# A change to a kernel

A Trainium2 kernel in raw Bass. Each change is traced through the code before it is run; then its result is given, and at the end why.

## The inputs

From the reference program:

~~~python
D_MODEL = 1024
BATCH = 1
SEQ = 512
DEPTH = 2
N_A_LAYERS = DEPTH // 2
N_B_LAYERS = DEPTH - N_A_LAYERS
NORM_EPS = 1e-6
RWKV_HEAD = 64
RWKV_HEADS = D_MODEL // RWKV_HEAD
DECAY_LORA = max(32, int(round(1.8 * (D_MODEL ** 0.5) / 32)) * 32)
AAA_LORA = max(32, int(round(1.8 * (D_MODEL ** 0.5) / 32)) * 32)
GATE_LORA = max(32, int(round(0.6 * (D_MODEL ** 0.8) / 32)) * 32)
GN_EPS = RWKV_HEAD * 1e-5
N_SHIFT_MIX = 6
DIL_PATTERNS = ((128, 1), (512, 4), (2048, 16))
N_DIL_GROUPS = len(DIL_PATTERNS)
DIL_HEADS = 8
DIL_HEAD_DIM = 64
Q_WIDTH = N_DIL_GROUPS * DIL_HEADS * DIL_HEAD_DIM
ATTN_OUT_WIDTH = DIL_HEADS * DIL_HEAD_DIM
N_EXPERT_GROUPS = 4
EXPERTS_PER_GROUP = 4
N_EXPERTS = N_EXPERT_GROUPS * EXPERTS_PER_GROUP
TOP_K_INNER = 2
EXPERT_HIDDEN = D_MODEL // 2
kernel_name = "yoco_rwkv7_dilated_hmoe"
~~~

The reference program's inputs, by name, type and shape:

~~~text
x: float32 [1, 512, 1024]
norm_mix_g: float32 [2, 1024]
norm_ffn_g: float32 [2, 1024]
rwkv_mu: float32 [1, 6, 1024]
rwkv_w_r: float32 [1, 1024, 1024]
rwkv_w_k: float32 [1, 1024, 1024]
rwkv_w_v: float32 [1, 1024, 1024]
rwkv_w0: float32 [1, 1024]
rwkv_w1: float32 [1, 1024, 64]
rwkv_w2: float32 [1, 64, 1024]
rwkv_a0: float32 [1, 1024]
rwkv_a1: float32 [1, 1024, 64]
rwkv_a2: float32 [1, 64, 1024]
rwkv_g1: float32 [1, 1024, 160]
rwkv_g2: float32 [1, 160, 1024]
rwkv_k_k: float32 [1, 1024]
rwkv_k_a: float32 [1, 1024]
rwkv_r_k: float32 [1, 16, 64]
rwkv_ln_w: float32 [1, 1024]
rwkv_ln_b: float32 [1, 1024]
rwkv_w_o: float32 [1, 1024, 1024]
kv_norm_g: float32 [1024]
w_kv: float32 [1024, 3072]
attn_w_q: float32 [1, 1024, 1536]
attn_w_o: float32 [1, 512, 1024]
moe_w_grp: float32 [2, 1024, 4]
moe_b_grp: float32 [2, 4]
moe_w_exp: float32 [2, 1024, 16]
moe_b_exp: float32 [2, 16]
moe_w_gate: float32 [2, 16, 1024, 512]
moe_w_up: float32 [2, 16, 1024, 512]
moe_w_down: float32 [2, 16, 512, 1024]
final_norm_g: float32 [1024]
~~~

## The kernel

This version passes the check below. Parts that the changes do not touch are left out, as marked.

~~~python
import concourse.bass as bass
from concourse import mybir
from contextlib import ExitStack
fp32 = mybir.dt.float32
i32 = mybir.dt.int32
fp32r = mybir.dt.float32r
ALU = mybir.AluOpType
ACT = mybir.ActivationFunctionType
AX = mybir.AxisListType
P = 128
T = 512
D = 1024
J = T // P
KT = D // P
HD = 64
H = D // HD
LORA = 64
GLORA = 160
C = 64
NC = T // C
# ... lines 21 to 25 left out
class Chain:
    def __init__(self, eng, sem):
        self.eng, self.sem, self.base, self.n = eng, sem, 0, 0
# ... lines 29 to 32 left out
    def wait(self):
        self.eng.wait_ge(self.sem, self.base + self.n)
    def link(self, ins):
        self.inc(ins)
        self.wait()
    def enter(self, i, per):
        self.before, self.per = self.base + self.n, per
# ... lines 40 to 46 left out
        self.nc, self.stage, self.sems = nc, stage + "_", []
# ... lines 48 to 52 left out
    def sb(self, name, shape, dt=fp32):
        return self.enter_context(self.nc.sbuf_tensor(self.stage + name, shape, dt))
    def ps(self, name, shape, dt=fp32):
        return self.enter_context(self.nc.psum_tensor(self.stage + name, shape, dt))
    def sem(self, name):
        self.sems.append(self.nc.alloc_semaphore(self.stage + name))
        return self.sems[-1]
def rwkv_project(nc, io, g, rw):
    with Scope(nc, "project") as s:
# ... lines 62 to 70 left out
        flat = lambda t: t[:, :, :].rearrange("p a b -> p (a b)")
# ... lines 72 to 83 left out
        bank = g["bank"]
# ... lines 85 to 92 left out
        for name, _ in order:
# ... lines 94 to 98 left out
        block = s.enter_context(nc.Block())
        @block.sync
        def _(sp):
            sp.dma_start(xtok, io["x"].rearrange("b (j p) d -> p (b j) d", p=P)).then_inc(x_in, 16)
            rows = [(MU, io["rwkv_mu"].rearrange("a m (k c) -> (a m k) c", c=P)), (W0, io["rwkv_w0"].rearrange("a (k c) -> (a k) c", c=P)),
# ... lines 104 to 140 left out
        def _(pe):
            pe.wait_ge(par_in, 16 * 9)
            nc.tensor.transpose(bank[7][:, 0:P], parrow[:, :], g["ident"][:, :]).then_inc(par_tr, 1)
# ... lines 144 to 148 left out
                    last = nc.tensor.transpose(bank[kt][:, P * j:P * j + P], xhat[:, j, P * kt:P * kt + P], g["ident"][:, :])
# ... lines 150 to 259 left out
        def _(act):
            act.wait_ge(x_in, 16)
            for j in range(J):
                nc.scalar.activation(xx[:, 0:2, :].rearrange("p a b -> p (a b)"), xtok[:, j, :], ACT.Square, accum_out=ss[:, j:j + 1]).then_inc(sumsq, 1)
                act.wait_ge(sumsq, j + 1)
            nc.scalar.activation(ss[:, :], ss[:, :], ACT.Sqrt, scale=1.0 / D, bias=g["eps"][:, 0:1]).then_inc(rms, 1)
            act.wait_ge(par_ok, 1)
            for kt in range(0, KT, 2):
                act.wait_ge(tr, kt + 1)
                nc.scalar.activation(xT[:, kt, 1:T + 1], bank[kt][:, :], ACT.Copy, scale=g["par"][:, GMIX + kt:GMIX + kt + 1]).then_inc(ev_t, 1)
            for name, i, u in evacuate(act, "A"):
                if name == "k" and i == 1 or name == "r" and i == 1:
                    act.wait_ge(unit, start[name])
                move(act, "A", name, i, u).then_inc(ev_act, 1)
        @block.vector
        def _(dve):
            dve.wait_ge(par_tr, 1)
            nc.vector.tensor_copy(g["par"][:, :], bank[7][:, 0:P]).then_inc(par_ok, 1)
# ... lines 278 to 286 left out
                nc.vector.tensor_scalar(xT[:, kt, 1:T + 1], bank[kt][:, :], g["par"][:, GMIX + kt:GMIX + kt + 1], None, ALU.mult).then_inc(ev_t, 1)
# ... lines 288 to 296 left out
            for i, (name, mu) in enumerate(order):
# ... lines 298 to 300 left out
                for kt in range(KT):
                    nc.vector.scalar_tensor_tensor(out=xm[i % 2][:, kt, :], in0=xx[:, kt, :], scalar=g["par"][:, MU + KT * mu + kt:MU + KT * mu + kt + 1],
                                                   in1=xT[:, kt, 1:T + 1], op0=ALU.mult, op1=ALU.add).then_inc(mixed, 1)
# ... lines 304 to 306 left out
def rwkv_operands(nc, io, g, rw):
    with Scope(nc, "operands") as s:
        r, k, w, a, n, e1, e2, tmp = (rw[x] for x in ["r", "k", "w", "a", "n", "e1", "e2", "tmp"])
# ... lines 310 to 312 left out
        bank = g["bank"]
        small, n_ok, sq_ok, sum_ok, root_ok, cs_ok, ex_ok = map(s.sem, ["small", "n_ok", "sq_ok", "sum_ok", "root_ok", "cs_ok", "ex_ok"])
        rcp, nn_ok, rate_ok, k_ok, rk_ok, bonus_mm, order, exp_ok = map(s.sem, ["rcp", "nn_ok", "rate_ok", "k_ok", "rk_ok", "bonus_mm", "dve_order", "exp_ok"])
        block = s.enter_context(nc.Block())
        @block.vector
        def _(dve):
            ch = Chain(dve, order)
            par = g["par"]
# ... lines 321 to 323 left out
            nc.vector.tensor_scalar(omk[:, :], par[:, KA_:KA_ + KT], -1.0, 1.0, ALU.mult, ALU.add).then_inc(small, 1)
            for i in range(2):
                nc.vector.tensor_scalar(hsel[:, :, i], par[:, RK_:RK_ + KT], g["blockones"][:, HD * i:HD * i + 1], None, ALU.mult).then_inc(small, 1)
            for m in range(KT):
                nc.vector.tensor_scalar(n[:, m, :], k[:, m, :], par[:, KK_ + m:KK_ + m + 1], None, ALU.mult).then_inc(n_ok, 1)
            ch.wait()
            for m in range(KT):
                nc.vector.tensor_tensor_scan(e1[:, m, :], reset[:, :], w[:, m, :], 0.0, ALU.mult, ALU.add).then_inc(cs_ok, 1)
            for m in range(KT):
                dve.wait_ge(cs_ok, m + 1)
                nc.vector.tensor_tensor(w[:, m, :], e1[:, m, :], w[:, m, :], ALU.subtract).then_inc(ex_ok, 1)
            for m in range(KT):
# ... lines 336 to 338 left out
                nc.vector.tensor_tensor(n[:, m, :], n[:, m, :], e2[:, m, :], ALU.mult).then_inc(nn_ok, 1)
            dve.wait_ge(sum_ok, KT)
            dve.wait_ge(small, 3)
            for m in range(KT):
                nc.vector.tensor_scalar(tmp[:, m, :], a[:, m, :], par[:, KA_ + m:KA_ + m + 1], omk[:, m:m + 1], ALU.mult, ALU.add).then_inc(rate_ok, 1)
# ... lines 344 to 350 left out
            for m in range(KT):
                dve.wait_ge(nn_ok, m + 1)
                last = nc.vector.scalar_tensor_tensor(out=a[:, m, :], in0=n[:, m, :], scalar=-1.0, in1=a[:, m, :], op0=ALU.mult, op1=ALU.mult)
            dve.wait_ge(bonus_mm, 1)
            nc.vector.tensor_copy(g["bonus"][:, :, :], bank[0][:, 0:J * H].rearrange("p (j h) -> p j h", j=J))
            dve.wait_ge(exp_ok, 3)
            for i in range(2):
                nc.vector.tensor_copy(rw["pc"][:, :, KT * i:KT * i + KT].rearrange("p c m -> p m c"), e1[HD * i:HD * i + HD, :, C - 1:T:C])
        @block.scalar
        def _(act):
            for m in range(KT):
                act.wait_ge(n_ok, m + 1)
                nc.scalar.activation(tmp[:, m, :], n[:, m, :], ACT.Square).then_inc(sq_ok, 1)
            for m in range(KT):
                act.wait_ge(sum_ok, m + 1)
                nc.scalar.activation(e2[:, m, :], bank[m][:, :], ACT.Sqrt).then_inc(root_ok, 1)
            act.wait_ge(ex_ok, KT)
            nc.scalar.activation(w[:, :, :], w[:, :, :], ACT.Exp, scale=DECAY).then_inc(exp_ok, 1)
            act.wait_ge(nn_ok, KT)
            nc.scalar.activation(e2[:, :, :], e1[:, :, :], ACT.Exp, scale=-DECAY).then_inc(exp_ok, 1)
            act.wait_ge(exp_ok, 2)
            nc.scalar.activation(e1[:, :, :], e1[:, :, :], ACT.Exp, scale=DECAY).then_inc(exp_ok, 1)
        @block.tensor
        def _(pe):
            for m in range(KT):
                pe.wait_ge(sq_ok, m + 1)
                nc.tensor.matmul(bank[m][:, :], g["blockones"][:, :], tmp[:, m, :], start=True, stop=True).then_inc(sum_ok, 1)
            pe.wait_ge(root_ok, KT)
            pe.wait_ge(small, 3)
            for m in range(KT):
                pe.wait_ge(rk_ok, m + 1)
                for j in range(J):
# ... lines 383 to 409 stand in the diff
        @block.sync
        def _(sp):
            for x in ["v_in", "y_st"]:
                sp.sem_inc(sem[x], 1)
            with sp.Fori(0, NC) as c:
                wait = waiter(sp, c)
                wait("o2_done", 2, 0)
                src = io["v_dram"][bass.ds(c * C, C), :]
                sp.dma_start(sv[C:P, :, :].rearrange("p h v -> p (h v)"), src).then_inc(sem["v_in"], 16)
                sp.dma_start(zv[C:P, :, :].rearrange("p h v -> p (h v)"), src).then_inc(sem["v_in"], 16)
                wait("so_ev", 4, 4)
                sp.dma_start(io["y_dram"][bass.ds(c * C, C), :], ybuf[C:P, :, :].rearrange("p h v -> p (h v)")).then_inc(sem["y_st"], 16)
# ... lines 422 to 609 stand in the diff
    with Scope(nc, "finish") as s:
        big = lambda x: rw[x][:, :, :].rearrange("p a b -> p (a b)").rearrange("p (j d) -> p j d", j=J)
        y, v, gate, sq, zT = big("r"), big("k"), big("w"), big("a"), rw["n"]
        ring = [rw[x][:, :, :] for x in ["e1", "e2"]]
        lnw, lnb = (rw["tmp"][:, 2 * i:2 * i + 2, :].rearrange("p a b -> p (a b)") for i in range(2))
        mu = s.sb("mu", [P, J, H])
        var = s.sb("var", [P, J, H])
        bank = g["bank"]
# ... lines 618 to 621 left out
        wide = lambda t, j: t[:, j, :].rearrange("p (h x) -> p h x", x=1).to_broadcast([P, H, HD])
        split = lambda t, j: t[:, j, :].rearrange("p (h x) -> p h x", h=H)
        block = s.enter_context(nc.Block())
        @block.sync
        def _(sp):
            tiles = lambda d: d.rearrange("(p j) d -> p j d", j=J)
            sp.dma_start(y, tiles(io["y_dram"])).then_inc(y_in, 16)
            sp.dma_start(v, tiles(io["v_dram"])).then_inc(vg_in, 16)
            sp.dma_start(gate, tiles(io["g_dram"])).then_inc(vg_in, 16)
            sp.dma_start(lnw, io["rwkv_ln_w"].to_broadcast([P, D])).then_inc(ln_in, 16)
            sp.dma_start(lnb, io["rwkv_ln_b"].to_broadcast([P, D])).then_inc(ln_in, 16)
            for i in range(2):
                sp.dma_start(ring[i], io["rwkv_w_o"][0, :, 512 * i:512 * i + 512].rearrange("(k p) n -> p k n", p=P)).then_inc(wo_in, 16)
            sp.dma_start(h[:, :, :], tiles(io["x"][0])).then_inc(h_in, 16)
        @block.vector
        def _(dve):
            dve.wait_ge(y_in, 16)
            ch = Chain(dve, order)
            for j in range(J):
                nc.vector.tensor_reduce(out=mu[:, j, :], in_=split(y, j), axis=AX.X, op=ALU.add).then_inc(mu_ok, 1)
            for j in range(J):
                dve.wait_ge(mu_ok, j + 1)
                ch.link(nc.vector.tensor_scalar(mu[:, j, :], mu[:, j, :], 1.0 / HD, None, ALU.mult))
                nc.vector.tensor_tensor(split(y, j), split(y, j), wide(mu, j), ALU.subtract).then_inc(cent_ok, 1)
            dve.wait_ge(vg_in, 32)
            for j in range(J):
                ch.inc(nc.vector.tensor_tensor(split(v, j), split(v, j), wide(g["bonus"], j), ALU.mult))
            for j in range(J):
                dve.wait_ge(sq_ok, j + 1)
                nc.vector.tensor_reduce(out=var[:, j, :], in_=split(sq, j), axis=AX.X, op=ALU.add).then_inc(var_ok, 1)
# ... lines 652 to 662 left out
            for u in range(2 * J):
                dve.wait_ge(o_done, u + 1)
                hh = h[:, u // 2, 512 * (u % 2):512 * (u % 2) + 512]
                nc.vector.tensor_tensor(hh, bank[u][:, :], hh, ALU.add).then_inc(h_ok, 1)
        @block.gpsimd
        def _(pool):
            ch = Chain(pool, pool_order)
            pool.wait_ge(ln_in, 32)
            for j in range(J):
                pool.wait_ge(rstd_ok, j + 1)
                ch.link(nc.gpsimd.tensor_tensor(split(y, j), split(y, j), wide(var, j), ALU.mult))
                ch.link(nc.gpsimd.tensor_tensor(y[:, j, :], y[:, j, :], lnw, ALU.mult))
                nc.gpsimd.tensor_tensor(y[:, j, :], y[:, j, :], lnb, ALU.add).then_inc(normed, 1)
        @block.scalar
        def _(act):
            for j in range(J):
                act.wait_ge(cent_ok, j + 1)
                nc.scalar.activation(sq[:, j, :], y[:, j, :], ACT.Square).then_inc(sq_ok, 1)
            for j in range(J):
                act.wait_ge(var_ok, j + 1)
                nc.scalar.activation(var[:, j, :], var[:, j, :], ACT.Sqrt, scale=1.0 / HD, bias=g["eps"][:, 1:2]).then_inc(root_ok, 1)
            for kt in range(0, KT, 2):
                act.wait_ge(tr, kt + 1)
                nc.scalar.activation(zT[:, kt, :], bank[kt][:, :], ACT.Copy).then_inc(ev_a, 1)
        @block.tensor
        def _(pe):
            pe.wait_ge(z_ok, J)
            for kt in range(KT):
                for j in range(J):
                    last = nc.tensor.transpose(bank[kt][:, P * j:P * j + P], y[:, j, P * kt:P * kt + P], g["ident"][:, :])
                last.then_inc(tr, 1)
            pe.wait_ge(ev_a, KT // 2)
            pe.wait_ge(ev_d, KT // 2)
            pe.wait_ge(wo_in, 32)
            for u in range(2 * J):
                for kt in range(KT):
                    last = nc.tensor.matmul(bank[u][:, :], zT[:, kt, P * (u // 2):P * (u // 2) + P], ring[u % 2][:, kt, :], start=kt == 0, stop=kt == KT - 1)
                last.then_inc(o_done, 1)
def moe(nc, io, g, layer):
    h, bank = g["h"], g["bank"]
    NE, NG, EG = 16, 4, 4
# ... lines 704 to 706 left out
    with Scope(nc, f"moe{layer}") as s:
# ... lines 708 to 745 left out
        comb_ok, turn = s.sem("comb_ok"), s.sem("turn")
# ... lines 747 to 754 left out
        block = s.enter_context(nc.Block())
# ... lines 756 to 784 left out
                ins = nc.tensor.transpose(bank[kt // 4][:, P * (kt % 4):P * (kt % 4) + P], xg[:, P * kt:P * kt + P], g["ident"][:, :])
# ... lines 786 to 790 left out
                ins = nc.tensor.transpose(bank[4][:, P * kt:P * kt + P], hid[:, P * kt:P * kt + P], g["ident"][:, :])
# ... lines 792 to 859 left out
        def _(sp):
# ... lines 861 to 867 left out
            def load_round(e, x):
                first = isinstance(e, int) and e == 0
# ... lines 870 to 885 left out
        def _(pool):
# ... lines 887 to 924 left out
        def _(act):
# ... lines 926 to 943 left out
            def round_(e, x):
                first, last = (isinstance(e, int) and e == v for v in (0, NE - 1))
                todo = ([] if first else [piece(e, x, k) for k in (4, 5)]) + [piece(e + 1, 1 - x, k) for k in range(2 if last else 4)]
                hi = lambda: split_hi(act, main, *todo.pop(0))
# ... lines 948 to 981 left out
        def _(dve):
# ... lines 983 to 1002 left out
            gm, psum, m1, m2, top, dd = v4[0], v4[1], v4[2], v4[3], v4[4], v4[5]
# ... lines 1004 to 1026 left out
            flat = lambda t: t[:, :, :, :].rearrange("p j g e -> p j (g e)")
# ... lines 1028 to 1056 left out
            def round_(e, x):
                first, last = (isinstance(e, int) and e == v for v in (0, NE - 1))
                todo = ([] if first else [piece(e, x, k) for k in (4, 5)]) + [piece(e + 1, 1 - x, k) for k in range(2 if last else 4)]
                lo = lambda: split_lo(dve, main, *todo.pop(0)[:2])
# ... lines 1061 to 1082 left out
            for j in range(J):
                dve.wait_ge(comb_in[j], 32)
                for k in range(2):
                    src = (xn if k == 0 else xnT2)[:, j, :]
# ... lines 1087 to 1089 left out
        def _(pe):
# ... lines 1091 to 1094 left out
                    last = nc.tensor.transpose(bank[kt][:, P * j:P * j + P], xn[:, j, P * kt:P * kt + P], g["ident"][:, :])
# ... lines 1096 to 1107 left out
            nc.tensor.transpose(bank[2][:, 0:NE * J], tokrow[:, :], g["ident"][0:NE * J, 0:NE * J]).then_inc(tok_tr, 1)
            pe.wait_ge(idx_ok, 1)
            pe_tokens(pe, main, 0)
            def round_(e, x):
                first, last = (isinstance(e, int) and e == v for v in (0, NE - 1))
                k = iter(range(6))
                at = lambda: piece(e, x, next(k))[:2]
# ... lines 1115 to 1141 left out
def attention(nc, io, g):
    h, bank = g["h"], g["bank"]
    G, AH = 3, 8
# ... lines 1145 to 1147 left out
    with Scope(nc, "attn") as s:
# ... lines 1149 to 1158 left out
        mask = [s.sb("mask0", [P, J, T]), s.sb("mask1", [P, P]), s.sb("mask2", [P, P])]
# ... lines 1160 to 1167 left out
        pool_order, mask_ok, res_mm, m2_ok, s_done, sm_ok, max_ok, p_ok, t_done, pt_ok, o_done, o_ev = map(
# ... lines 1169 to 1175 left out
        block = s.enter_context(nc.Block())
# ... lines 1177 to 1182 left out
        def _(sp):
            def load(i, src, k, need):
                if need:
                    sp.wait_ge(unit, need)
                sp.dma_start(ring[i][:, :, :] if k == KT else ring[i][:, :, :].rearrange("p a b -> p (a b)").rearrange("p (a b) -> p a b", a=k),
                             src.rearrange("(k p) n -> p k n", p=P)).then_inc(slab_in[i], 16)
            for gi in range(G):
                for i, src in enumerate([io["w_kv"][:, W * gi:W * gi + W], io["attn_w_q"][0, :, W * gi:W * gi + W],
                                         io["w_kv"][:, W * (G + gi):W * (G + gi) + W]]):
                    load(i, src, KT, 12 * (gi - 1) + 4 * (i + 1) if gi else 0)
            load(0, io["attn_w_o"][0], W // P, 12 * (G - 1) + 4)
        @block.gpsimd
        def _(pool):
# ... lines 1196 to 1212 left out
        def _(act):
# ... lines 1214 to 1247 left out
        def _(dve):
# ... lines 1249 to 1256 left out
                V.tensor_scalar(xk[:, kt, :], bank[kt][:, :], g["par"][:, GKV + kt:GKV + kt + 1], None, ALU.mult).then_inc(xk_ok, 1)
# ... lines 1258 to 1264 left out
            def output(u):
                gi, hh, js = units[u]
                dve.wait_ge(o_done, u + 1)
                src = bank[5 + u % 2][:, 0:HD * len(js)].rearrange("p (j v) -> p j v", j=len(js))
# ... lines 1269 to 1292 left out
            for gi in range(G):
                ins = V.tensor_tensor(negm[:, gi, :, :], negm[:, gi, :, :], least[:, :, :], ALU.subtract)
# ... lines 1295 to 1308 left out
            heads = lambda t, j: t[:, j, :].rearrange("p (h v) -> p h v", h=AH)
# ... lines 1310 to 1318 left out
            for u in range(2 * J):
                dve.wait_ge(out_done, u + 1)
                hh = h[:, u // 2, 512 * (u % 2):512 * (u % 2) + 512]
                V.tensor_tensor(hh, bank[u][:, :], hh, ALU.add).then_inc(h_ok, 1)
        @block.tensor
        def _(pe):
# ... lines 1325 to 1327 left out
                    last = nc.tensor.transpose(bank[kt][:, P * j:P * j + P], xhat[:, j, P * kt:P * kt + P], g["ident"][:, :])
# ... lines 1329 to 1348 left out
            def scores(u):
                gi, hh, js = units[u]
                rows = slice(HD * (hh % 2), HD * (hh % 2) + HD)
# ... lines 1352 to 1358 left out
            def values(u):
                gi, hh, js = units[u]
# ... lines 1361 to 1370 left out
            for u in range(NU):
# ... lines 1372 to 1377 left out
                    ins = nc.tensor.transpose(bank[3 + u % 2][:, P * i:P * i + P], pr[u % 2][:, P * i:P * i + P], g["ident"][:, :])
                ins.then_inc(t_done, 1)
# ... lines 1380 to 1385 left out
                    ins = nc.tensor.transpose(bank[b][:, P * j:P * j + P], oacc[0][:, j, P * b:P * b + P], g["ident"][:, :])
# ... lines 1387 to 1396 left out
def final_norm(nc, io, g, out):
    h = g["h"]
    with Scope(nc, "final") as s:
# ... lines 1400 to 1403 left out
        block = s.enter_context(nc.Block())
        @block.sync
        def _(sp):
            sp.dma_start(gb[:, :], io["final_norm_g"].rearrange("(a d) -> a d", a=1).to_broadcast([P, D])).then_inc(g_in, 16)
            for j in range(J):
                sp.wait_ge(done, j + 1)
                sp.dma_start(out[0].rearrange("(p j) d -> p j d", j=J)[:, j, :], h[:, j, :]).then_inc(stored, 16)
            sp.wait_ge(stored, 16 * J)
        @block.scalar
        def _(act):
            for j in range(J):
                nc.scalar.activation(junk[:, :], h[:, j, :], ACT.Square, accum_out=ss[:, j:j + 1]).then_inc(sumsq, 1)
                act.wait_ge(sumsq, j + 1)
            nc.scalar.activation(ss[:, :], ss[:, :], ACT.Sqrt, scale=1.0 / D, bias=g["eps"][:, 0:1]).then_inc(rms, 1)
        @block.vector
        def _(dve):
            dve.wait_ge(rms, 1)
            nc.vector.reciprocal(rstd[:, :], ss[:, :]).then_inc(rstd_ok, 1)
            dve.wait_ge(rstd_ok, 1)
            dve.wait_ge(g_in, 16)
            for j in range(J):
                nc.vector.scalar_tensor_tensor(out=h[:, j, :], in0=h[:, j, :], scalar=rstd[:, j:j + 1], in1=gb[:, :], op0=ALU.mult, op1=ALU.mult).then_inc(done, 1)
_EXTRA = 0
def build(nc, io, out):
    top = Scope(nc, "all")
    with top:
# ... lines 1430 to 1436 stand in the diff
        io["g_dram"] = nc.dram_tensor("g_dram", [T, D], fp32).ap()
        for i in range(2):
            io[f"xn_dram{i}"] = nc.dram_tensor(f"xn_dram{i}", [T, D], fp32).ap()
            io[f"tok_dram{i}"] = nc.dram_tensor(f"tok_dram{i}", [16 * T, 1], fp32).ap()
            io[f"out_dram{i}"] = nc.dram_tensor(f"out_dram{i}", [16 * T, D], fp32).ap()
        io["y_dram"] = nc.dram_tensor("y_dram", [T, D], fp32).ap()
        io["v_dram"] = nc.dram_tensor("v_dram", [T, D], fp32).ap()
        with nc.Block() as block:
            @block.gpsimd
            def _(pool):
                ch = Chain(pool, g["ready"])
                ones = lambda name, v=1.0: ch.inc(nc.gpsimd.memset(g[name][:, :], v))
                ones("ident", 0.0)
                ones("blockones", 0.0)
                for name in ["upper", "chmask", "lowmask", "ones"]:
                    ones(name)
                ch.inc(nc.gpsimd.memset(g["eps"][:, 0:1], NORM_EPS))
                ch.link(nc.gpsimd.memset(g["eps"][:, 1:2], GN_EPS))
                def keep(m, fill, op, base, step, per_partition):
                    ch.link(nc.gpsimd.affine_select(out=m, in_=m, compare_op=op, fill=fill, base=base,
                                                    pattern=[[step, m.shape[1]]], channel_multiplier=per_partition))
                for name, n, step, base, per_partition in (("down4", 4, -1, 4, 0), ("base16", 16, P, 0, 0), ("tokid", J, 1, 0, J)):
                    ch.link(nc.gpsimd.iota(g["ints"][:, 0:n], pattern=[[step, n]], base=base, channel_multiplier=per_partition))
                    ch.link(nc.gpsimd.tensor_copy(g[name][:, :], g["ints"][:, 0:n]))
                keep(g["ident"][:, :], 1.0, ALU.not_equal, 0, -1, 1)
                keep(g["upper"][:, :], 0.0, ALU.is_ge, -1, 1, -1)
                for rows, base in ((P, C), (C, 0)):
                    for x in range(2):
# ... lines 1465 to 1470 stand in the diff
            rwkv_project(nc, io, g, rw)
            for x in ["n", "e1", "e2", "tmp"]:
                rw[x] = s.sb("rw_" + x, [P, KT, T])
            rw["pc"] = s.sb("rw_pc", [C, NC, H])
            rwkv_operands(nc, io, g, rw)
# ... lines 1476 to 1485 left out
        with Scope(nc, "end") as s:
            dump = s.sem("dump")
            with nc.Block() as block:
                @block.sync
                def _(sp):
                    sp.dma_start(out[0].rearrange("(p j) d -> p j d", j=J), g["h"][:, :, :]).then_inc(dump, 16)
                    sp.wait_ge(dump, 16)
# ... lines 1493 to 1513 left out
~~~

## The check

Each version is built for the chip and then run in the instruction-level simulator with its race detector on. The run must end, and the outputs must be finite and agree with the reference within bounds. A version can fail by a data race, a semaphore race, a deadlock, NaN or inf, wrong values, a read of memory that it has not written, or a refusal by the build. The simulator fills memory that was never written with NaN and refuses most reads of bytes that still belong to an earlier tile. The race detector takes semaphore waits and drains, with what follows from them, as order. Queue order serves between TensorE's matmuls and transposes, except in the row-tile case below; on another engine it does not order a compute instruction's write after an earlier compute instruction's read, whatever the distance. It also counts as data races, when nothing orders them, two engines on one PSUM bank and 32-partition quadrant, reads included; two matmuls from different row tiles of one tiling mode into one bank and quadrant; and two Pool instructions in which different Q7 cores both read or both write the same 16 partitions, the cores being counted from each operand's start partition. A wait on an engine's compute instruction covers its earlier compute instructions. Most reads of SBUF or PSUM bytes last written under another tensor's name are refused, padding included.

## Change 1, to the kernel above

~~~diff
--- before.py
+++ after.py
@@ -383,27 +383,35 @@
                     last = nc.tensor.matmul(bank[0][:, H * j + 2 * m:H * j + 2 * m + 2], tmp[:, m, j:T:J], hsel[:, m, :], start=True, stop=True)
             last.then_inc(bonus_mm, 1)
 def rwkv_chunks(nc, io, g, rw):
+    PAIRS, GP = H // 2, 4
     with Scope(nc, "chunks") as s:
         r, k, w, a, n, e1, e2, tmp = (rw[x] for x in ["r", "k", "w", "a", "n", "e1", "e2", "tmp"])
         tf = tmp[:, :, :].rearrange("p a b -> p (a b)")
         AR, BK, BKS = (tf[:, 1024 * i:1024 * i + 1024].rearrange("p (m x t) -> p m x t", m=KT, x=2) for i in range(3))
         first = s.sb("first", [P, H, 2 * C])
         second = s.sb("second", [P, H, 2 * C])
-        nq = s.sb("nq", [C, H, 2, C])
-        nt = s.sb("nt", [C, H, C])
+        nq = s.sb("nq", [P, PAIRS, 2, C])
+        nt = s.sb("nt", [P, PAIRS, C])
+        be = s.sb("be", [P, PAIRS, 2, C])
+        n_diag, t_diag, q_diag = (s.sb(x, [P, PAIRS, 2 * C]) for x in ["n_diag", "t_diag", "q_diag"])
         sv = s.sb("sv", [P, H, HD])
         zv = s.sb("zv", [P, H, HD])
         decayed = s.sb("decayed", [C, H, HD])
         ybuf = s.sb("ybuf", [P, H, HD])
         bank = g["bank"]
-        names = ["ar_ok", "bk_ok", "bks_ok", "lh_ok", "mm_done", "n_done", "t_done", "me_ok", "ne_ok", "te_ok", "q_ok", "lv_done",
+        names = ["ar_ok", "bk_ok", "bks_ok", "lh_ok", "mm_done", "n_done", "t_done", "me_ok", "ne_ok", "te_ok", "q_ok", "lv_done", "td_ok", "nd_ok",
                  "nq_ev", "nt_ev", "o1_done", "z_ev", "yp_ev", "fe_done", "fe_ev_d", "fe_ev_a", "o2_done", "so_ev", "dec_ok", "v_in", "y_st"]
         sem = {x: s.sem(x) for x in names}
         setup, turn = s.sem("setup"), s.sem("turn")
         heads = lambda b: slice(b, H, 2)
-        NW = [1, 2, 2, 2, 1, 1]
-        NQ_PER, NT_PER = 4 * sum(NW), 20
-        nq_after = lambda lv, q: 4 * sum(NW[:lv]) + (q + 1) * NW[lv]
+        half = lambda b: slice(C * b, C * b + C)
+        pairs = lambda gr: slice(GP * gr, GP * gr + GP)
+        spread = lambda t, m: t.rearrange("p (x t) -> p x t", x=1).to_broadcast([t.shape[0], m, t.shape[1]])
+        QUARTERS = [0, 2, 1, 3]
+        NW, TW = [3, 4, 4, 3, 1, 2], [3, 3, 3, 3, 2]
+        NQ_PER, NT_PER = 2 * sum(NW), 2 * sum(TW)
+        nq_after = lambda lv, gr: 2 * sum(NW[:lv]) + (gr + 1) * NW[lv]
+        nt_after = lambda lv, gr: 2 * sum(TW[:lv]) + (gr + 1) * TW[lv]
         block = s.enter_context(nc.Block())
         def waiter(eng, c):
             return lambda name, per, k: eng.wait_ge(sem[name], c * per + (k + 1))
@@ -422,188 +430,199 @@
             sp.wait_ge(sem["y_st"], 16 * NC + 1)
         @block.gpsimd
         def _(pool):
-            for x in ["ar_ok", "q_ok", "dec_ok"]:
+            for x in ["ar_ok", "bk_ok", "bks_ok", "lh_ok", "q_ok", "dec_ok"]:
                 pool.sem_inc(sem[x], 1)
             nc.gpsimd.memset(sv[0:C, :, :], 0.0).then_inc(setup, 1)
+            pool.wait_ge(setup, 1)
             nc.gpsimd.memset(second[C:P, :, C:2 * C], 0.0).then_inc(setup, 1)
             pool.wait_ge(setup, 2)
             with pool.Fori(0, NC) as c:
                 wait = waiter(pool, c)
                 wait("t_done", 2, 0)
+                wait("n_done", 2, 0)
+                pool.sem_inc(turn, 1)
+                at = bass.ds(c * C, C)
+                nc.gpsimd.tensor_tensor(BK[:, :, 0, :], a[:, :, at], e2[:, :, at], ALU.mult).then_inc(sem["bk_ok"], 1)
+                nc.gpsimd.tensor_tensor(BK[:, :, 1, :], k[:, :, at], e2[:, :, at], ALU.mult).then_inc(sem["bk_ok"], 1)
+                last_decay = e1[:, :, bass.ds(c * C + (C - 1), 1)].to_broadcast([P, KT, C])
+                for i in range(2):
+                    wait("bk_ok", 2, i + 1)
+                    pool.sem_inc(turn, 1)
+                    nc.gpsimd.tensor_tensor(BKS[:, :, i, :], BK[:, :, i, :], last_decay, ALU.mult).then_inc(sem["bks_ok"], 1)
                 wait("lh_ok", 2, 0)
-                at = bass.ds(c * C, C)
+                pool.sem_inc(turn, 1)
                 nc.gpsimd.tensor_tensor(AR[:, :, 0, :], n[:, :, at], w[:, :, at], ALU.mult).then_inc(sem["ar_ok"], 1)
                 nc.gpsimd.tensor_tensor(AR[:, :, 1, :], r[:, :, at], e1[:, :, at], ALU.mult).then_inc(sem["ar_ok"], 1)
+                wait("ar_ok", 2, 2)
+                wait("o1_done", 2, 0)
+                for i in range(2):
+                    pool.sem_inc(turn, 1)
+                    nc.gpsimd.tensor_copy(first[0:C, 8 * i:8 * i + 8, :], AR[half(i), :, :, :].rearrange("p m x t -> p m (x t)")).then_inc(sem["lh_ok"], 1)
+                    wait("lh_ok", 2, i + 1)
                 wait("so_ev", 4, 0)
                 for i in range(2):
+                    pool.sem_inc(turn, 1)
                     nc.gpsimd.tensor_tensor(decayed[:, i::2, :], sv[0:C, i::2, :],
                                             rw["pc"][:, bass.ds(c, 1), KT * i:KT * i + KT].rearrange("p a (m x) -> p (a m) x", x=1).to_broadcast([C, KT, HD]),
                                             ALU.mult).then_inc(sem["dec_ok"], 1)
-                for b in range(2):
-                    wait("ne_ok", 2, b + 1)
-                    nc.gpsimd.tensor_tensor(nq[:, 8 * b:8 * b + 8, 1, :], nq[:, 8 * b:8 * b + 8, 0, :],
-                                            g["ident"][0:C, 0:C].rearrange("p (x t) -> p x t", x=1).to_broadcast([C, 8, C]), ALU.add).then_inc(sem["q_ok"], 1)
+                    wait("dec_ok", 2, i + 1)
+                wait("ne_ok", 2, 2)
+                for gr in range(2):
+                    nc.gpsimd.tensor_tensor(nq[:, pairs(gr), 1, :], nq[:, pairs(gr), 0, :], spread(g["ident2"][:, :], GP), ALU.add).then_inc(sem["q_ok"], 1)
         @block.scalar
         def _(act):
-            for x in ["lh_ok", "te_ok", "nt_ev", "z_ev", "fe_ev_a"]:
+            for x in ["te_ok", "td_ok", "nd_ok", "nt_ev", "z_ev", "fe_ev_a"]:
                 act.sem_inc(sem[x], 1)
             with act.Fori(0, NC) as c:
                 wait = waiter(act, c)
-                wait("ar_ok", 2, 2)
-                wait("o1_done", 2, 0)
-                for i in range(2):
-                    nc.scalar.activation(first[0:C, 8 * i:8 * i + 8, :], AR[HD * i:HD * i + HD, :, :, :].rearrange("p m x t -> p m (x t)"), ACT.Copy).then_inc(sem["lh_ok"], 1)
                 for b in range(2):
                     wait("t_done", 2, b + 1)
-                    for rows in (slice(0, C), slice(C, P)):
-                        for par in range(2):
-                            ins = nc.scalar.activation(second[rows, 8 * par + 4 * b:8 * par + 4 * b + 4, 0:C],
-                                                 bank[6 + b][rows, :].rearrange("p (m r k) -> p m r k", m=4, r=2)[:, :, par, :], ACT.Copy)
-                        ins.then_inc(sem["te_ok"], 1)
+                    src = bank[6 + b][:, :].rearrange("p (m r k) -> p m r k", m=GP, r=2)
+                    for par in range(2):
+                        nc.scalar.activation(be[half(par), pairs(b), 0, :], src[0:C, :, par, :], ACT.Copy).then_inc(sem["te_ok"], 1)
+                        nc.scalar.activation(second[C:P, 8 * par + GP * b:8 * par + GP * b + GP, 0:C], src[C:P, :, par, :], ACT.Copy).then_inc(sem["te_ok"], 1)
+                for i, q in enumerate(QUARTERS):
+                    wait("me_ok", 12, 3 * i + 1)
+                    nc.scalar.activation(t_diag[half(q // 2), pairs(q % 2), half(q // 2)], nt[half(q // 2), pairs(q % 2), :], ACT.Copy).then_inc(sem["td_ok"], 1)
+                for b in range(2):
+                    wait("ne_ok", 2, b + 1)
+                    nc.scalar.activation(n_diag[half(b), :, half(b)], nq[half(b), :, 0, :], ACT.Copy).then_inc(sem["nd_ok"], 1)
                 for lv in range(5):
-                    for q in range(4):
-                        wait("lv_done", 24, 4 * lv + q + 1)
-                        nc.scalar.activation(nt[:, 4 * q:4 * q + 4, :], bank[4 + q][0:C, 0:4 * C].rearrange("p (h t) -> p h t", h=4), ACT.Copy).then_inc(sem["nt_ev"], 1)
+                    for gr in range(2):
+                        wait("lv_done", 12, 2 * lv + gr + 1)
+                        src = bank[2 + gr][:, 0:GP * C].rearrange("p (h t) -> p h t", h=GP)
+                        for b in range(2):
+                            nc.scalar.activation(t_diag[half(b), pairs(gr), half(b)], src[half(b), :, :], ACT.Copy).then_inc(sem["nt_ev"], 1)
+                        if lv < 4:
+                            nc.scalar.activation(nt[:, pairs(gr), :], src, ACT.Copy).then_inc(sem["nt_ev"], 1)
                 for b in range(2):
                     wait("o1_done", 2, b + 1)
                     nc.scalar.activation(zv[0:C, heads(b), :], bank[4 + b][0:C, :].rearrange("p (h v) -> p h v", h=8), ACT.Copy).then_inc(sem["z_ev"], 1)
-                for q in (1, 3):
-                    wait("fe_done", 4, q + 1)
-                    nc.scalar.activation(second[0:C, 4 * q:4 * q + 4, :], bank[q][0:C, :].rearrange("p (h x) -> p h x", h=4), ACT.Copy).then_inc(sem["fe_ev_a"], 1)
+                for gr in range(2):
+                    wait("fe_done", 2, gr + 1)
+                    nc.scalar.activation(second[0:C, 8 + GP * gr:8 + GP * gr + GP, :], bank[gr][C:P, :].rearrange("p (h x) -> p h x", h=GP), ACT.Copy).then_inc(sem["fe_ev_a"], 1)
         @block.vector
         def _(dve):
-            for x in ["bk_ok", "bks_ok", "me_ok", "ne_ok", "nq_ev", "yp_ev", "fe_ev_d", "so_ev"]:
+            for x in ["me_ok", "ne_ok", "nq_ev", "yp_ev", "fe_ev_d", "so_ev"]:
                 dve.sem_inc(sem[x], 1)
             mask = g["chmask"]
+            for t in (n_diag, t_diag, q_diag):
+                nc.vector.memset(t[:, :, :], 0.0).then_inc(setup, 1)
+            dve.wait_ge(setup, 5)
             with dve.Fori(0, NC) as c:
                 wait = waiter(dve, c)
-                at = bass.ds(c * C, C)
-                wait("t_done", 2, 0)
-                nc.vector.tensor_tensor(BK[:, :, 0, :], a[:, :, at], e2[:, :, at], ALU.mult).then_inc(sem["bk_ok"], 1)
-                nc.vector.tensor_tensor(BK[:, :, 1, :], k[:, :, at], e2[:, :, at], ALU.mult).then_inc(sem["bk_ok"], 1)
-                last_decay = e1[:, :, bass.ds(c * C + (C - 1), 1)].to_broadcast([P, KT, C])
-                for i in range(2):
-                    wait("bk_ok", 2, i + 1)
-                    nc.vector.tensor_tensor(BKS[:, :, i, :], BK[:, :, i, :], last_decay, ALU.mult).then_inc(sem["bks_ok"], 1)
-                for q in range(4):
-                    wait("mm_done", 4, q + 1)
-                    b = bank[q][:, :].rearrange("p (h x) -> p h x", h=4)
-                    hh = slice(4 * q, 4 * q + 4)
-                    m3 = lambda rows, lo, hi: mask[rows, lo:hi].rearrange("p (x t) -> p x t", x=1).to_broadcast([C, 4, hi - lo])
-                    nc.vector.tensor_tensor(nt[:, hh, :], b[0:C, :, 0:C], m3(slice(0, C), 0, C), ALU.mult).then_inc(sem["me_ok"], 1)
-                    nc.vector.tensor_tensor(second[0:C, hh, C:2 * C], b[0:C, :, C:2 * C], m3(slice(0, C), C, 2 * C), ALU.mult).then_inc(sem["me_ok"], 1)
-                    nc.vector.tensor_tensor(first[C:P, hh, :], b[C:P, :, :], m3(slice(C, P), 0, 2 * C), ALU.mult).then_inc(sem["me_ok"], 1)
+                for i, q in enumerate(QUARTERS):
+                    wait("mm_done", 4, i + 1)
+                    b = bank[q][:, :].rearrange("p (h x) -> p h x", h=GP)
+                    top, at = half(q // 2), pairs(q % 2)
+                    nc.vector.tensor_tensor(nt[top, at, :], b[0:C, :, 0:C], spread(mask[0:C, 0:C], GP), ALU.mult).then_inc(sem["me_ok"], 1)
+                    nc.vector.tensor_tensor(be[top, at, 1, :], b[0:C, :, C:2 * C], spread(mask[0:C, C:2 * C], GP), ALU.mult).then_inc(sem["me_ok"], 1)
+                    nc.vector.tensor_tensor(first[C:P, GP * q:GP * q + GP, :], b[C:P, :, :], spread(mask[C:P, :], GP), ALU.mult).then_inc(sem["me_ok"], 1)
                 for b in range(2):
                     wait("n_done", 2, b + 1)
-                    nc.vector.tensor_tensor(nq[:, 8 * b:8 * b + 8, 0, :], bank[4 + b][0:C, :].rearrange("p (h t) -> p h t", h=8),
-                                            g["lowmask"][:, :].rearrange("p (x t) -> p x t", x=1).to_broadcast([C, 8, C]), ALU.mult).then_inc(sem["ne_ok"], 1)
+                    nc.vector.tensor_tensor(nq[half(b), :, 0, :], bank[4 + b][0:C, :].rearrange("p (h t) -> p h t", h=8),
+                                            spread(g["lowmask"][:, :], 8), ALU.mult).then_inc(sem["ne_ok"], 1)
                 for lv in range(6):
-                    if lv == 5:
-                        wait("y_st", 16, 0)
-                        for b in range(2):
-                            wait("o1_done", 2, b + 1)
-                            nc.vector.tensor_copy(ybuf[C:P, heads(b), :], bank[4 + b][C:P, :].rearrange("p (h v) -> p h v", h=8)).then_inc(sem["yp_ev"], 1)
-                    for q in range(4):
-                        wait("lv_done", 24, 4 * lv + q + 1)
-                        b = bank[q][0:C, :].rearrange("p (h x t) -> p h x t", h=4, x=2)
-                        hh = slice(4 * q, 4 * q + 4)
+                    for gr in range(2):
+                        wait("lv_done", 12, 2 * lv + gr + 1)
+                        b = bank[gr][:, :].rearrange("p (h x t) -> p h x t", h=GP, x=2)
+                        at = pairs(gr)
                         if lv == 0:
-                            wait("q_ok", 2, q // 2 + 1)
-                        if lv < 4:
-                            nc.vector.tensor_copy(nq[:, hh, 0, :], b[:, :, 0, :]).then_inc(sem["nq_ev"], 1)
-                        if lv > 0:
-                            nc.vector.tensor_tensor(nq[:, hh, 1, :], b[:, :, 1, :], nq[:, hh, 1, :], ALU.add).then_inc(sem["nq_ev"], 1)
-                for q in (0, 2):
-                    wait("fe_done", 4, q + 1)
-                    nc.vector.tensor_copy(second[0:C, 4 * q:4 * q + 4, :], bank[q][0:C, :].rearrange("p (h x) -> p h x", h=4)).then_inc(sem["fe_ev_d"], 1)
+                            wait("q_ok", 2, gr + 1)
+                        if 0 < lv < 5:
+                            nc.vector.tensor_tensor(nq[:, at, 1, :], b[:, :, 1, :], nq[:, at, 1, :], ALU.add).then_inc(sem["nq_ev"], 1)
+                        if lv < 3:
+                            nc.vector.tensor_copy(nq[:, at, 0, :], b[:, :, 0, :]).then_inc(sem["nq_ev"], 1)
+                        for x in range(2):
+                            if lv < 4:
+                                nc.vector.tensor_copy(n_diag[half(x), at, half(x)], b[half(x), :, 0, :]).then_inc(sem["nq_ev"], 1)
+                            if lv == 5:
+                                nc.vector.tensor_tensor(q_diag[half(x), at, half(x)], b[half(x), :, 1, :], nq[half(x), at, 1, :], ALU.add).then_inc(sem["nq_ev"], 1)
+                wait("y_st", 16, 0)
+                for b in range(2):
+                    wait("o1_done", 2, b + 1)
+                    nc.vector.tensor_copy(ybuf[C:P, heads(b), :], bank[4 + b][C:P, :].rearrange("p (h v) -> p h v", h=8)).then_inc(sem["yp_ev"], 1)
+                for gr in range(2):
+                    wait("fe_done", 2, gr + 1)
+                    nc.vector.tensor_copy(second[0:C, GP * gr:GP * gr + GP, :], bank[gr][0:C, :].rearrange("p (h x) -> p h x", h=GP)).then_inc(sem["fe_ev_d"], 1)
                 wait("dec_ok", 2, 2)
                 wait("yp_ev", 2, 2)
                 for b in range(2):
                     wait("o2_done", 2, b + 1)
-                    o = bank[6 + b][:, :].rearrange("p (h v) -> p h v", h=8)
+                    o = bank[4 + b][:, :].rearrange("p (h v) -> p h v", h=8)
                     nc.vector.tensor_tensor(sv[0:C, heads(b), :], o[0:C, :, :], decayed[:, heads(b), :], ALU.add).then_inc(sem["so_ev"], 1)
                     nc.vector.tensor_tensor(ybuf[C:P, heads(b), :], o[C:P, :, :], ybuf[C:P, heads(b), :], ALU.add).then_inc(sem["so_ev"], 1)
         @block.tensor
         def _(pe):
             for x in ["mm_done", "n_done", "t_done", "lv_done", "o1_done", "fe_done", "o2_done"]:
                 pe.sem_inc(sem[x], 1)
-            pe.wait_ge(setup, 2)
+            pe.wait_ge(setup, 5)
             head = lambda place: (2 * place, 0) if place < 8 else (2 * (place - 8) + 1, 1)
+            flat = lambda t: t.rearrange("p x t -> p (x t)")
             with pe.Fori(0, NC) as c:
                 wait = waiter(pe, c)
+                wait("bks_ok", 2, 2)
+                wait("te_ok", 8, 0)
+                for m in range(KT):
+                    ins = nc.tensor.transpose(bank[6 + m // 4][:, 128 * (m % 4):128 * (m % 4) + 128], flat(BKS[:, m, :, :]), g["ident"][:, :])
+                    if m % 4 == 3:
+                        ins.then_inc(sem["t_done"], 1)
                 wait("ar_ok", 2, 2)
                 wait("bk_ok", 2, 2)
                 wait("fe_ev_d", 2, 0)
                 wait("fe_ev_a", 2, 0)
-                for place in range(H):
-                    h, par = head(place)
-                    rows = slice(HD * par, HD * par + HD)
-                    ins = nc.tensor.matmul(bank[place // 4][:, 128 * (place % 4):128 * (place % 4) + 128],
-                                           BK[rows, h // 2, :, :].rearrange("p x t -> p (x t)"), AR[rows, h // 2, :, :].rearrange("p x t -> p (x t)"), start=True, stop=True)
-                    if place % 4 == 3:
-                        ins.then_inc(sem["mm_done"], 1)
-                wait("z_ev", 2, 0)
-                wait("yp_ev", 2, 0)
+                for q in QUARTERS:
+                    for place in range(GP * q, GP * q + GP):
+                        h, par = head(place)
+                        ins = nc.tensor.matmul(bank[q][:, 128 * (place % 4):128 * (place % 4) + 128],
+                                               flat(BK[half(par), h // 2, :, :]), flat(AR[half(par), h // 2, :, :]), start=True, stop=True)
+                    ins.then_inc(sem["mm_done"], 1)
+                wait("so_ev", 4, 0)
                 pe.sem_inc(turn, 1)
                 for place in range(H):
                     h, par = head(place)
-                    rows = slice(HD * par, HD * par + HD)
                     ins = nc.tensor.matmul(bank[4 + place // 8][0:C, C * (place % 8):C * (place % 8) + C],
-                                           AR[rows, h // 2, 0, :], BK[rows, h // 2, 0, :], start=True, stop=True)
+                                           AR[half(par), h // 2, 0, :], BK[half(par), h // 2, 0, :], start=True, stop=True)
                     if place % 8 == 7:
                         ins.then_inc(sem["n_done"], 1)
-                wait("bks_ok", 2, 2)
-                wait("so_ev", 4, 0)
-                for m in range(KT):
-                    ins = nc.tensor.transpose(bank[6 + m // 4][:, 128 * (m % 4):128 * (m % 4) + 128], BKS[:, m, :, :].rearrange("p x t -> p (x t)"), g["ident"][:, :])
-                    if m % 4 == 3:
-                        ins.then_inc(sem["t_done"], 1)
                 for lv in range(6):
-                    if lv == 5:
-                        wait("lh_ok", 2, 2)
-                        wait("v_in", 32, 32)
-                        for b in range(2):
-                            wait("nt_ev", NT_PER, 16 + b + 1)
-                            for i in range(8):
-                                ins = nc.tensor.matmul(bank[4 + b][:, HD * i:HD * i + HD], first[:, 8 * b + i, :], sv[:, 2 * i + b, :], start=True, stop=True)
-                            ins.then_inc(sem["o1_done"], 1)
-                    for q in range(4):
+                    for gr in range(2):
                         if lv == 0:
-                            wait("me_ok", 12, 3 * (q + 1))
+                            wait("me_ok", 12, 6 * (gr + 1))
                             wait("ne_ok", 2, 2)
-                            if q >= 2:
-                                wait("te_ok", 4, 2 * (q - 1))
+                            wait("td_ok", 4, 2 * (gr + 1))
+                            wait("nd_ok", 2, 2)
                         else:
-                            wait("nq_ev", NQ_PER, nq_after(lv - 1, q))
-                            wait("nt_ev", NT_PER, 4 * (lv - 1) + q + 1)
+                            wait("nq_ev", NQ_PER, nq_after(lv - 1, gr))
+                            wait("nt_ev", NT_PER, nt_after(lv - 1, gr))
                         if lv == 1:
-                            wait("q_ok", 2, q // 2 + 1)
-                        pe.sem_inc(turn, 1)
-                        for i in range(4):
-                            place = 4 * q + i
-                            lo, hi = (0, 1) if lv == 0 else (0, 2) if lv < 4 else (1, 2)
-                            ins = nc.tensor.matmul(bank[q][0:C, 128 * i + C * lo:128 * i + C * hi], nt[:, place, :],
-                                                   nq[:, place, lo:hi, :].rearrange("p x t -> p (x t)"), start=True, stop=True)
+                            wait("q_ok", 2, gr + 1)
+                        lo, hi = (0, 1) if lv == 0 else (0, 2) if lv < 4 else (1, 2)
+                        for i in range(GP):
+                            ins = nc.tensor.matmul(bank[gr][:, 2 * C * i + C * lo:2 * C * i + C * hi], t_diag[:, GP * gr + i, :],
+                                                   flat(nq[:, GP * gr + i, lo:hi, :]), start=True, stop=True)
                         if lv < 5:
-                            for i in range(4):
-                                place = 4 * q + i
-                                ins = nc.tensor.matmul(bank[4 + q][0:C, C * i:C * i + C], nq[:, place, 0, :], nt[:, place, :], start=True, stop=True)
+                            for i in range(GP):
+                                ins = nc.tensor.matmul(bank[2 + gr][:, C * i:C * i + C], n_diag[:, GP * gr + i, :], nt[:, GP * gr + i, :], start=True, stop=True)
                         ins.then_inc(sem["lv_done"], 1)
-                for q in range(4):
-                    wait("nq_ev", NQ_PER, nq_after(5, q))
-                    wait("te_ok", 4, 4)
-                    pe.sem_inc(turn, 1)
-                    for i in range(4):
-                        place = 4 * q + i
-                        ins = nc.tensor.matmul(bank[q][0:C, 128 * i:128 * i + 128], nq[:, place, 1, :], second[0:C, place, :], start=True, stop=True)
+                wait("lh_ok", 2, 2)
+                wait("v_in", 32, 32)
+                for b in range(2):
+                    for i in range(8):
+                        ins = nc.tensor.matmul(bank[4 + b][:, HD * i:HD * i + HD], first[:, 8 * b + i, :], sv[:, 2 * i + b, :], start=True, stop=True)
+                    ins.then_inc(sem["o1_done"], 1)
+                wait("te_ok", 8, 8)
+                for gr in range(2):
+                    wait("nq_ev", NQ_PER, nq_after(5, gr))
+                    for i in range(GP):
+                        ins = nc.tensor.matmul(bank[gr][:, 128 * i:128 * i + 128], q_diag[:, GP * gr + i, :], flat(be[:, GP * gr + i, :, :]), start=True, stop=True)
                     ins.then_inc(sem["fe_done"], 1)
-                wait("nt_ev", NT_PER, 20)
                 for b in range(2):
                     wait("z_ev", 2, b + 1)
-                    wait("fe_ev_d", 2, b + 1)
-                    wait("fe_ev_a", 2, b + 1)
+                    wait("yp_ev", 2, b + 1)
+                    wait("fe_ev_a" if b else "fe_ev_d", 2, 2)
                     for i in range(8):
-                        ins = nc.tensor.matmul(bank[6 + b][:, HD * i:HD * i + HD], second[:, 8 * b + i, :], zv[:, 2 * i + b, :], start=True, stop=True)
+                        ins = nc.tensor.matmul(bank[4 + b][:, HD * i:HD * i + HD], second[:, 8 * b + i, :], zv[:, 2 * i + b, :], start=True, stop=True)
                     ins.then_inc(sem["o2_done"], 1)
 def rwkv_finish(nc, io, g, rw):
     h = g["h"]
@@ -1430,7 +1449,7 @@
         g = {
             "ident": top.sb("ident", [P, P]), "par": top.sb("par", [P, P]), "eps": top.sb("eps", [P, 2]),
             "blockones": top.sb("blockones", [P, P]), "chmask": top.sb("chmask", [P, P]), "upper": top.sb("upper", [P, P]), "ones": top.sb("ones", [P, P]), "h": top.sb("h", [P, J, D]),
-            "down4": top.sb("down4", [P, 4]), "base16": top.sb("base16", [P, 16]), "tokid": top.sb("tokid", [P, J]), "ints": top.sb("ints", [P, 16], i32), "lowmask": top.sb("lowmask", [C, C]), "bonus": top.sb("bonus", [P, J, H]),
+            "ident2": top.sb("ident2", [P, C]), "down4": top.sb("down4", [P, 4]), "base16": top.sb("base16", [P, 16]), "tokid": top.sb("tokid", [P, J]), "ints": top.sb("ints", [P, 16], i32), "lowmask": top.sb("lowmask", [C, C]), "bonus": top.sb("bonus", [P, J, H]),
             "bank": [top.ps(f"bank{i}", [P, 512]) for i in range(8)],
             "ready": top.sem("constants_ready"),
         }
@@ -1465,6 +1484,7 @@
                         keep(g["chmask"][0:rows, C * x:C * x + C], 0.0, ALU.is_ge, base - 1 + x, 1, -1)
                 keep(g["lowmask"][:, :], 0.0, ALU.is_ge, -1, -1, 1)
                 for i in range(2):
+                    ch.link(nc.gpsimd.tensor_copy(g["ident2"][HD * i:HD * i + HD, :], g["ident"][HD * i:HD * i + HD, HD * i:HD * i + HD]))
                     ch.link(nc.gpsimd.memset(g["blockones"][HD * i:HD * i + HD, HD * i:HD * i + HD], 1.0))
         with Scope(nc, "rwkv") as s:
             rw = {n: s.sb("rw_" + n, [P, KT, T]) for n in "rkwa"}
~~~

### Trace

1. The diff in order.
 - Buffers: `nq`, `nt` shrink to pair layout on 128 partitions; `be`, `n_diag`, `t_diag`, `q_diag` are new. Semaphores `td_ok`, `nd_ok` are new. `NW`, `TW` set the counts.
 - Pool: takes over `BK`, `BKS` and the `first[0:C]` copy; adds `wait_ge(setup, 1)` between its two memsets; bumps `turn`.
 - Scalar: evacuates transposes into `be` and `second`, fills `t_diag`, `n_diag`, `nt`, `zv` and half of `second[0:C]`.
 - Vector: three memsets that also raise `setup`, then the masks, levels, `ybuf`, half of `second[0:C]` and the state.
 - Tensor: transposes first, block-diagonal levels in banks 0-3, both output products in banks 4-5.
 - Globals: `ident2`, filled by linked Pool copies.

2. Do the per-chunk counts match? `nq_ev` by level: lv0 is one copy plus two diag copies = 3; lv1 and lv2 are add, copy, two diag = 4; lv3 is add plus two = 3; lv4 is 1; lv5 is 2. That equals `NW`, 34 in total over two groups. `nt_ev`: two diag plus one `nt` for lv0-3, two at lv4, equal to `TW`, 28 in total. `te_ok` is 2·2·2 = 8, `td_ok` 4, `nd_ok` 2, `lv_done` 12, `me_ok` 12. With the initial 1, chunk 0 waits for `nq_ev` 4 for (lv0, gr0); chunk 7 waits for 7·34+4 = 242. The counts agree.

3. Can the engines wait in a ring? Pool's head of chunk waits for `t_done`, `n_done` with k=0, the previous chunk. Tensor waits `bks_ok`, transposes, waits `ar_ok`, then multiplies. Scalar does te, td, nd, then levels; Vector does me, ne, then levels with `q_ok`. Pool reaches `q_ok` after `o1_done` and `so_ev`, both k=0. The `o1` product sits after lv5 and needs `lh_ok` and `v_in`, neither of which waits on this chunk's later work. Every initial `sem_inc` named in a k=0 wait is present. No ring.

4. Do PSUM banks collide? At lv0, gr0 waits for `me_ok` 6, which covers `QUARTERS` entries 0 and 2, exactly banks 0 and 2; gr1 covers 1 and 3. Scalar reads of banks 2-3 are closed by `nt_ev` before the next level. `fe` reads split at partition 64 of a bank, as do `z_ev` and `yp_ev`: different quadrants, which the Trainium skill's PSUM page allows. `o2` waits for both evacuations of bank 4+b. Row tiles: quarters 0,1 use rows 0-63 and quarters 2,3 rows 64-127, each in its own bank. The `n` products likewise use bank 4 and bank 5. Clear.

5. Are SBUF overwrites ordered? `nq[:, at, 0, :]` is overwritten by Vector at lv0; its readers are Tensor (`lv_done`), Scalar (`nd_ok` waited by Tensor first) and Pool (`q_ok`). `AR` waits for `lh_ok` and `n_done`; `BKS` for `t_done`; `BK` for `n_done`. `be` and `first[C:P]` follow `t_done` or `mm_done` of the new chunk, which cover earlier Tensor reads. `q_diag` at lv5 reads the slot-1 sum of lv4, waited by Tensor before lv5. Closed.

6. Do values and space hold? At lv4 only slot 1 and `n_diag` from lv3 are needed, so skipping slot 0 from lv3 is consistent; `q_diag` holds the final sum on both halves. Bank rows C:P of `fe` go to places 8+, which is parity 1. Space: operands 131072, `h` 16384, `first`/`second` 16384, the new group 22528, `sv`/`zv`/`decayed`/`ybuf` 16384, six constants 3072, small ones about 1450. That is about 207270 bytes against about 212992: it fits as far as printed lines show.

7. Are the new operands legal? Vector sums with a PSUM input have one SBUF input, so no pair starts in different quadrants. Pool touches no PSUM. `first[0:C]` copies from `AR[half(1)]` are separated by `lh_ok` waits and preceded by `ar_ok`, so cores that differ in partitions are ordered there. `ident2` copies are linked before use. The diagonals' off blocks are zeroed before Tensor's `setup` 5.

8. Who raises `setup`? Pool: `nc.gpsimd.memset(sv[0:C, :, :], 0.0).then_inc(setup, 1)`, `pool.wait_ge(setup, 1)`, second memset with `then_inc(setup, 1)`, `pool.wait_ge(setup, 2)`. Vector, at the same time: three `nc.vector.memset(...).then_inc(setup, 1)`, then `dve.wait_ge(setup, 5)`. The waits for 5 need all five increments, whichever order, so they are sound. Is anything ordering Vector's three after Pool's waits? Between block entry and the memsets Vector has only `dve.sem_inc` lines on other semaphores, and no wait.

9. Pool's wait for 1 can therefore be met by Pool's `sv` memset or by Vector's `n_diag` memset; its wait for 2 by whichever two of five land first. On a schedule where Vector finishes two first, Pool passes both waits with its own memsets in flight. In the old code only Pool raised `setup`, so `setup` 2 was exact. This is a wait that different increments can meet.

10. Does a wrong value follow? Pool first reads `sv` after its own `bk_ok`, `ar_ok` and `lh_ok` waits, which cover its earlier memsets, and Tensor waits for 5. These reads are protected elsewhere; the ambiguity of the semaphore itself remains. `turn` is now raised by Pool and Tensor too, but no printed line in this stage waits on it.

11. Weighing: levels, banks, counts and overwrites hold. The one fault is the intermediate waits on `setup` shared by two unordered engines, present at the very start of the stage on every schedule as an unordered pair. The forecast is a semaphore race; the remaining doubt is that these reads have another covering wait.

Verdict before the run: it fails with a semaphore race (chance of passing: 21 in 100).

### Result

The version failed with a semaphore race.

~~~text
SemaphoreRace: Pool (I-1129) waits for semaphore $128 chunks_setup >= 1, which can be met by Pool (I-1127) (incremented it to 1) and also by DVE (I-1338) (incremented it to 2), DVE (I-1339) (incremented it to 3), DVE (I-1340) (incremented it to 4): on hardware the wait may pass after either.
~~~

## Trying a fix

Steps 8 and 9 found this fault. Pool I-1127 brings `chunks_setup` to 1, yet DVE I-1338, I-1339 and I-1340 can also meet Pool I-1129's wait. A repair must order Vector's three increments after both of Pool's; one Vector wait does so for both Pool waits and keeps totals of 5.

~~~diff
--- before.py
+++ after.py
@@ -507,4 +507,5 @@
                 dve.sem_inc(sem[x], 1)
             mask = g["chmask"]
+            dve.wait_ge(setup, 2)
             for t in (n_diag, t_diag, q_diag):
                 nc.vector.memset(t[:, :, :], 0.0).then_inc(setup, 1)
~~~

Pool alone can now raise `setup` to 2, and Vector's increments follow both of them, so neither Pool wait can be met by a Vector memset. The waits for 5 still need all five. Pool waits on nothing from Vector before its second memset, so no ring arises; counts, space and semaphores stay as they were. The remaining risk is a later race in the chunk loop that this early fault hid; a recount of its PSUM and buffer waits shows none. Chance of passing: 85 in 100.

The patched version passed the check.

The run confirms that the one added wait clears the check; the patched version was not run on a chip. It cures the fault: no `setup` increment from Vector can occur before both of Pool's, so Pool's waits for 1 and for 2 become exact. The try's "must" is too strong: a separate semaphore for Vector's three memsets, with Tensor waiting for both semaphores, would also make Pool's waits exact by the rule. The wait that was added gives up the overlap of Vector's three memsets with Pool's two. Everything else in the change stays, and the printed lines show no other place to mend.

## Why change 1 failed

The check's rule decides: no wait may be met by different increments unless those it did not count are ordered after the wait, or after the increments that it counted. Vector's three had neither order. In the earlier kernel only Pool raised `setup`, so its wait for 2 was exact.

On a chip an early pass likely harms no read of the memset bytes (not run). Tensor still needs all five increments, and Pool reads `sv` only after waits on its own later instructions, such as `bk_ok`. By the Trainium skill's GPSIMD page each core takes up an instruction after finishing its share of the one before, so those completions cover the memsets.

The trace in hindsight. Steps 8 and 9 decided it, and they hold. The recounts agree: `nq_ev` 34, `nt_ev` 28 and `lv_done` 12 per chunk, 242 for chunk 7, and 22528 bytes for the new group. The pass of the patched version, which keeps the level counts, bank use and Pool operands, settles steps 2 to 7 for the check. Step 10's view that the reads are covered elsewhere stands by the code. Of the two engines that it names as raising `turn`, only Pool is new in the printed lines: Tensor raised it in the earlier kernel too. Step 6 rested its space total on the printed allocations only.

To carry over. When a second engine starts to raise a semaphore that another engine waits on at intermediate values, check each such wait: it stays unambiguous if it needs every increment, or if the increments it does not count are ordered after it or after those it counts.
